# A change to a kernel

A Trainium2 kernel in Tile for eight cores. Each change is traced through the code before it is run; then its result is given, and at the end why.

## The reference

~~~python
import jax, jax.numpy as jnp
from jax import lax
import numpy as np
D_MODEL = 1024
BATCH = 1
SEQ = 1024
DEPTH = 2
N_MIXERS = 2
N_LAYERS_A = (DEPTH + N_MIXERS - 1) // N_MIXERS
N_LAYERS_B = DEPTH // N_MIXERS
LRU_WIDTH = D_MODEL
LRU_HEADS = 4
LRU_HEAD_DIM = LRU_WIDTH // LRU_HEADS
CONV_WIDTH = 4
LRU_C = 8.0
MIN_RAD = 0.9
MAX_RAD = 0.999
POOL_WINDOWS = (2, 4, 8, 16)
POOL_GROUPS = len(POOL_WINDOWS)
POOL_GROUP_DIM = D_MODEL // POOL_GROUPS
D_FF = 4 * D_MODEL
N_MOD = 6
EPS = 1e-6
kernel_name = "hybrid_rglru_multiscale_pool_adaln"
def rms_norm(x, g):
    xf = x.astype(jnp.float32)
    y = xf * lax.rsqrt(jnp.mean(xf * xf, axis=-1, keepdims=True) + EPS)
    return (y * g.astype(jnp.float32)).astype(x.dtype)
def modulate(h, shift, scale):
    return h * (1.0 + scale[:, None, :]) + shift[:, None, :]
def causal_depthwise_conv(x, w, b):
    s = x.shape[1]
    xp = jnp.pad(x, ((0, 0), (CONV_WIDTH - 1, 0), (0, 0)))
    y = xp[:, 0:s] * w[0]
    for k in range(1, CONV_WIDTH):
        y = y + xp[:, k:k + s] * w[k]
    return y + b
def _lru_combine(left, right):
    a1, b1 = left
    a2, b2 = right
    return a1 * a2, a2 * b1 + b2
def block_diag_linear(x, w, b):
    bsz, s, _ = x.shape
    xh = x.reshape(bsz, s, LRU_HEADS, LRU_HEAD_DIM)
    y = jnp.einsum("bshi,hij->bshj", xh, w) + b
    return y.reshape(bsz, s, LRU_WIDTH)
def rg_lru(x, w_a, b_a, w_x, b_x, lam):
    gate_r = jax.nn.sigmoid(block_diag_linear(x, w_a, b_a)).astype(jnp.float32)
    gate_i = jax.nn.sigmoid(block_diag_linear(x, w_x, b_x)).astype(jnp.float32)
    log_a = LRU_C * gate_r * jax.nn.log_sigmoid(lam.astype(jnp.float32))
    a = jnp.exp(log_a)
    mult = jnp.sqrt(-jnp.expm1(2.0 * log_a))
    u = mult * (gate_i * x.astype(jnp.float32))
    _, h = lax.associative_scan(_lru_combine, (a, u), axis=1)
    return h.astype(x.dtype)
def recurrent_mixer(h, w_y, b_y, w_in, b_in, conv_w, conv_b, w_a, b_a, w_x, b_x, lam, w_out, b_out):
    gate_branch = jax.nn.gelu(jnp.einsum("bsd,dw->bsw", h, w_y) + b_y)
    xr = jnp.einsum("bsd,dw->bsw", h, w_in) + b_in
    xr = causal_depthwise_conv(xr, conv_w, conv_b)
    xr = rg_lru(xr, w_a, b_a, w_x, b_x, lam)
    return jnp.einsum("bsw,wd->bsd", xr * gate_branch, w_out) + b_out
def pool_mixer(h, w_pool, pool_scale):
    bsz, s, _ = h.shape
    hf = h.astype(jnp.float32)
    counts = jnp.arange(1, s + 1, dtype=jnp.float32)
    outs = []
    for g, win in enumerate(POOL_WINDOWS):
        xg = hf[..., g * POOL_GROUP_DIM:(g + 1) * POOL_GROUP_DIM]
        cs = jnp.cumsum(xg, axis=1)
        cs_lag = jnp.pad(cs, ((0, 0), (win, 0), (0, 0)))[:, :s]
        mean = (cs - cs_lag) / jnp.minimum(counts, float(win))[None, :, None]
        outs.append(mean - xg)
    pooled = jnp.stack(outs, axis=2).astype(h.dtype)
    mixed = jnp.einsum("bsgi,gij->bsgj", pooled, w_pool).reshape(bsz, s, D_MODEL)
    return mixed * pool_scale
def sq_relu_mlp(h, w1, w2):
    u = jax.nn.relu(jnp.einsum("bsd,df->bsf", h, w1))
    return jnp.einsum("bsf,fd->bsd", u * u, w2)
def setup_float32(seed: int = 0) -> dict:
    key = jax.random.key(0)
    ks = jax.random.split(key, 26)
    f32 = jnp.float32
    nrm = lambda k, shape, s: (jax.random.normal(k, shape, f32) * s)
    d, w, hd, na, nb = D_MODEL, LRU_WIDTH, LRU_HEAD_DIM, N_LAYERS_A, N_LAYERS_B
    rad = jnp.sqrt(jax.random.uniform(ks[15], (na, w), f32, MIN_RAD ** 2, MAX_RAD ** 2))
    return {
        "x": nrm(ks[0], (BATCH, SEQ, d), 1.0),
        "c": nrm(ks[1], (BATCH, d), 1.0),
        "w_mod": nrm(ks[2], (DEPTH, d, N_MOD * d), 0.5 * d ** -0.5),
        "b_mod": nrm(ks[3], (DEPTH, N_MOD * d), 0.02),
        "norm_mix_g": 1.0 + nrm(ks[4], (DEPTH, d), 0.05),
        "norm_ffn_g": 1.0 + nrm(ks[5], (DEPTH, d), 0.05),
        "lru_w_y": nrm(ks[6], (na, d, w), d ** -0.5),
        "lru_b_y": nrm(ks[7], (na, w), 0.02),
        "lru_w_in": nrm(ks[8], (na, d, w), d ** -0.5),
        "lru_b_in": nrm(ks[9], (na, w), 0.02),
        "lru_conv_w": nrm(ks[10], (na, CONV_WIDTH, w), CONV_WIDTH ** -0.5),
        "lru_conv_b": nrm(ks[11], (na, w), 0.02),
        "lru_w_a": nrm(ks[12], (na, LRU_HEADS, hd, hd), hd ** -0.5),
        "lru_b_a": nrm(ks[13], (na, LRU_HEADS, hd), 0.02),
        "lru_w_x": nrm(ks[14], (na, LRU_HEADS, hd, hd), hd ** -0.5),
        "lru_b_x": nrm(ks[16], (na, LRU_HEADS, hd), 0.02),
        "lru_lambda": jnp.log(rad) - jnp.log1p(-rad),
        "lru_w_out": nrm(ks[17], (na, w, d), w ** -0.5),
        "lru_b_out": nrm(ks[18], (na, d), 0.02),
        "pool_w": nrm(ks[19], (nb, POOL_GROUPS, POOL_GROUP_DIM, POOL_GROUP_DIM), POOL_GROUP_DIM ** -0.5),
        "pool_scale": 1.0 + nrm(ks[20], (nb, d), 0.1),
        "ffn_w1": nrm(ks[21], (DEPTH, d, D_FF), d ** -0.5),
        "ffn_w2": nrm(ks[22], (DEPTH, D_FF, d), D_FF ** -0.5),
        "final_norm_g": 1.0 + nrm(ks[23], (d,), 0.05),
    }
def reference_float32(x, c, w_mod, b_mod, norm_mix_g, norm_ffn_g, lru_w_y, lru_b_y, lru_w_in, lru_b_in,
              lru_conv_w, lru_conv_b, lru_w_a, lru_b_a, lru_w_x, lru_b_x, lru_lambda, lru_w_out,
              lru_b_out, pool_w, pool_scale, ffn_w1, ffn_w2, final_norm_g):
    cond = jax.nn.silu(c)
    for i in range(DEPTH):
        mod = jnp.einsum("bd,de->be", cond, w_mod[i]) + b_mod[i]
        sh_m, sc_m, gt_m, sh_f, sc_f, gt_f = jnp.split(mod, N_MOD, axis=-1)
        h = modulate(rms_norm(x, norm_mix_g[i]), sh_m, sc_m)
        j = i // N_MIXERS
        if i % N_MIXERS == 0:
            y = recurrent_mixer(h, lru_w_y[j], lru_b_y[j], lru_w_in[j], lru_b_in[j],
                                lru_conv_w[j], lru_conv_b[j], lru_w_a[j], lru_b_a[j],
                                lru_w_x[j], lru_b_x[j], lru_lambda[j], lru_w_out[j], lru_b_out[j])
        else:
            y = pool_mixer(h, pool_w[j], pool_scale[j])
        x = x + gt_m[:, None, :] * y
        h = modulate(rms_norm(x, norm_ffn_g[i]), sh_f, sc_f)
        x = x + gt_f[:, None, :] * sq_relu_mlp(h, ffn_w1[i], ffn_w2[i])
    return rms_norm(x, final_norm_g)
_drawn_inputs = setup_float32
def setup_float32(seed=0):
    import zlib
    import numpy as np
    out = dict(_drawn_inputs(seed))
    spreads = {}
    factors = {'norm_mix_g': 3.223,
     'lru_b_y': 8.0,
     'lru_b_in': 5.359,
     'lru_conv_b': 5.288,
     'lru_b_a': 8.0,
     'lru_b_x': 8.0,
     'lru_b_out': 8.0,
     'norm_ffn_g': 3.31,
     'pool_scale': 3.232}
    for name, (base, spread) in spreads.items():
        noise = np.random.default_rng([zlib.crc32(name.encode()), seed]).standard_normal(out[name].shape)
        drawn = base * np.exp(spread * noise) if base else spread * noise
        out[name] = __import__('jax').numpy.asarray(drawn.astype(out[name].dtype))
    for name, factor in factors.items():
        out[name] = (out[name] * factor).astype(out[name].dtype)
    return out
def setup_inputs():
    return {k: jnp.asarray(v).astype(jnp.bfloat16) for k, v in setup_float32(0).items()}
def reference(**inputs):
    out = reference_float32(**{k: v.astype(jnp.float32) for k, v in inputs.items()})
    return jax.tree.map(lambda v: v.astype(jnp.bfloat16), out)
~~~

## The kernel

This version passes the check below. Parts that the changes do not touch are left out, as marked.

~~~python
import numpy as np
import ml_dtypes
from concourse import mybir
import concourse.bass as bass
from concourse.libnrt import get_dma_mask_from_physical, logical_to_physical_core_id, PhysicalAddress
F32 = mybir.dt.float32
BF = mybir.dt.bfloat16
ALU = mybir.AluOpType
ACT = mybir.ActivationFunctionType
EPS = 1e-6
WINS = (2, 4, 8, 16)
def input_shard_spec():
    h = "hbm"
    return {
        "lru_w_y": (None, None, h), "lru_w_in": (None, None, h),
        "lru_b_y": (None, h), "lru_b_in": (None, h),
        "lru_conv_w": (None, None, h), "lru_conv_b": (None, h),
        "lru_w_a": (None, h, None, None), "lru_w_x": (None, h, None, None),
        "lru_b_a": (None, h, None), "lru_b_x": (None, h, None),
        "lru_lambda": (None, h), "lru_w_out": (None, h, None),
        "ffn_w1": (None, None, h), "ffn_w2": (None, h, None),
    }
# ... lines 23 to 48 left out
def kernel(tc, ins, outs):
    nc = tc.nc
    out = outs[0]
    POOL = mybir.EngineType.Pool
    EO = {POOL, mybir.EngineType.PE, mybir.EngineType.Activation, mybir.EngineType.DVE}
# ... lines 54 to 57 left out
    pid = nc.sync.partition_id()
# ... lines 59 to 61 left out
    with es:
# ... lines 63 to 68 left out
        V, S, G, PE = nc.vector, nc.scalar, nc.gpsimd, nc.tensor
        def mm(name="mm"):
            return pp.tile([128, 512], F32, name=name, tag="mm")
        def sm(name="sm"):
            return ps.tile([128, 512], F32, name=name, tag="sm")
        def T(shape, dt, name, tag=None):
            return cp.tile(shape, dt, name=name, tag=tag or name)
        SYNC = mybir.DependencyInfo(mybir.DependencyClass.Sync, mybir.DependencyReason.DATA)
        issued = []
        pace = [4]
        def load(dst, src):
            i = nc.sync.dma_start(out=dst, in_=src)
            if len(issued) >= pace[0]:
                tc.add_manual_dep(i.ins, issued[-pace[0]], SYNC, reason="load pacing")
            issued.append(i.ins.name)
            return i
        def after(i, depth):
            issued.extend([i.ins.name] * depth)
            pace[0] = depth
        def load_split(dst, src, n):
            k = dst.shape[1] // n
            for i in range(n):
                load(dst[:, i * k:(i + 1) * k], src[:, i * k:(i + 1) * k])
        rows1 = T([8, 256], F32, "rows1")
        rows2 = T([32, 128], F32, "rows2")
# ... lines 94 to 96 left out
        idf = T([128, 128], F32, "idf")
        G.memset(idf[:], 0.0)
        G.affine_select(out=idf[:], in_=idf[:], compare_op=ALU.not_equal, fill=1.0, base=0,
                        pattern=[[-1, 128]], channel_multiplier=1)
# ... lines 101 to 104 left out
        def table(func):
            S.activation(dum[:], dum[:], func)
        lamr = T([4, 128], BF, "lamr")
        S.dma_start(out=lamr[:], in_=ins["lru_lambda"].rearrange("l (t p) -> (l t) p", p=128))
# ... lines 109 to 121 left out
        G.dma_start(out=bm1[:], in_=ins["b_mod"][0:1, bass.ds(gpid * 256, 256)])
        for i in range(2):
            G.dma_start(out=xt[i], in_=ins["x"][0, bass.ds(gbase + i * 128, 128), :])
        G.dma_start(out=xh[:], in_=ins["x"][0, bass.ds((gbase + 1020) % 1024, 4), :])
        cst = T([128, 32], F32, "cst")
        nc.sync.dma_start(out=cst[:], in_=cst_d[bass.ds(pid, 1), :, :].rearrange("r p c -> (r p) c"))
        prmA = T([24, 128], BF, "prmA")
        prmB = T([44, 128], BF, "prmB")
        def rows_load(tile, srcs):
            a = 0
            for n, src in srcs:
                G.dma_start(out=tile[a:a + n, :], in_=src)
                a += n
# ... lines 135 to 141 left out
        def load_w1(l, hfs=(0, 1), ks=range(8)):
            if hfs[0] == 0:
                w1[l] = wp.tile([128, 8, 2048], BF, name=f"w1_{l}", tag="wff")
            v = ins["ffn_w1"][l].rearrange("(k p) f -> p k f", p=128)
            for hf in hfs:
                for i in ks:
                    load(w1[l][:, i, hf * 1024:(hf + 1) * 1024], v[:, i, hf * 1024:(hf + 1) * 1024])
        def load_w2(l, lo, hi):
            if lo == 0:
                w2[l] = wp.tile([128, 16, 1024], BF, name=f"w2_{l}", tag="wff")
            v = ins["ffn_w2"][l].rearrange("(k p) f -> p k f", p=128)
            for i in range(lo, hi):
                load(w2[l][:, i:i + 1], v[:, i:i + 1])
        idb = T([128, 128], BF, "idb")
        V.tensor_copy(idb[:], idf[:])
        wps0 = [None]
        def warm(n):
            w_ = sm("warm")
            for i in range(n):
                PE.matmul(w_[:, 0:128], lhsT=ones[:], rhs=ones[:], start=True, stop=True)
        with tc.collective(replica_groups=[list(range(8))],
# ... lines 163 to 218 left out
            wmm = wp.tile([128, 8, 1280], BF, name="wmm", tag="wff")
# ... lines 220 to 229 left out
            inc = cc.remote_dma_broadcast_einops(rows1[:], mrow[:], remote_sem=sems[0], repeat="R p f -> S (R p) f")
            cc.wait_inc(sems[0], inc, acquire=[rows1[:]])
            rows_load(prmB, (
                (4, ins["lru_b_a"].rearrange("l h (t p) -> (l h t) p", p=128)),
# ... lines 234 to 244 left out
            def halo_tr():
                for d in range(8):
                    PE.transpose(hxb[:, d, :], xh[:, d * 128:(d + 1) * 128], idb[0:4, 0:4])
            def halo_st():
                for d in range(8):
                    PE.matmul(hsp[:, 0:4], lhsT=ones[:], rhs=hsq[:, d, :], start=d == 0, stop=d == 7)
# ... lines 251 to 256 left out
            def rt_tr(i):
                for d in range(8):
                    rtb = rts[d // 4][:].bitcast(BF).rearrange("p (a c) -> p a c", a=4)
                    PE.transpose(rtb[:, d % 4, i * 128:(i + 1) * 128], xt[i][:, d * 128:(d + 1) * 128], idb[:])
# ... lines 261 to 281 left out
            def ht_tr(i):
                for d in (0, 4, 1, 5, 2, 6, 3, 7):
                    PE.transpose(htb[d // 4][:, d % 4, i * 128:(i + 1) * 128], xn[i][:, d * 128:(d + 1) * 128], idb[:])
# ... lines 285 to 293 left out
            def diag(q):
                V.tensor_scalar(dg[:, q, :], idb[:], PA[:, 4 + q:5 + q], None, ALU.mult)
# ... lines 296 to 310 left out
            PA = T([128, 24], F32, "PA")
# ... lines 312 to 317 left out
            for fp in range(2):
# ... lines 319 to 330 left out
                if fp == 0:
                    ppb = sm("ppb")
                    PE.transpose(ppb[:].bitcast(BF)[:, 0:44], prmB[:], idb[0:44, 0:44])
                    PB = T([128, 44], F32, "PB")
# ... lines 335 to 342 left out
            def wy_mm(f):
                p_ = mm("yg")
                for k in range(8):
                    PE.matmul(p_[:, 0:256], lhsT=wy[:, k, f * 128:(f + 1) * 128], rhs=hT[:, k, 4:260], start=k == 0, stop=k == 7)
                ygp.append(p_)
            xc = T([128, 4, 256], BF, "xc")
            def conv(f):
                p_ = mm("cv") if f < 2 else sm("cv2")
                for k in range(4):
                    PE.matmul(p_[:, 0:256], lhsT=dg[:, k * 4 + f, :], rhs=xr[:, f, 1 + k:257 + k], start=k == 0, stop=k == 3)
                V.tensor_scalar(xc[:, f, :], p_[:, 0:256], PA[:, 20 + f:21 + f], None, ALU.add)
# ... lines 354 to 360 left out
            def gate(f):
                hh, jt = f // 2, f % 2
                p_ = mm("gate")
                for g, w in enumerate((wa, wx)):
                    for it in range(2):
                        PE.matmul(p_[:, g * 256:g * 256 + 256], lhsT=w[:, 2 * hh + it, jt * 128:(jt + 1) * 128],
                                  rhs=xc[:, 2 * hh + it, :], start=it == 0, stop=it == 1)
                S.activation(thr[:, f, :], p_[:, 0:256], ACT.Tanh, bias=bah[:, f:f + 1], scale=0.5, accum_out=thsum[:, f:f + 1])
                S.activation(thi[:, f, :], p_[:, 256:512], ACT.Tanh, bias=bah[:, 4 + f:5 + f], scale=0.5)
            def gate_v(f):
                V.tensor_scalar(thr[:, f, :], thr[:, f, :], 1.0, k2[:, f:f + 1], ALU.add, ALU.mult)
                V.scalar_tensor_tensor(out=uu[:, f, :], in0=thi[:, f, :], scalar=1.0, in1=xc[:, f, :], op0=ALU.add, op1=ALU.mult)
            def head(hh):
                hs_ = slice(2 * hh, 2 * hh + 2)
                S.activation(tl[:, hs_, :], thr[:, hs_, :], ACT.Tanh, scale=-0.5)
                S.activation(av[:, hs_, :], thr[:, hs_, :], ACT.Exp)
            def head_u(hh):
                hs_ = slice(2 * hh, 2 * hh + 2)
                V.scalar_tensor_tensor(out=uu[:, hs_, :], in0=av[:, hs_, :], scalar=1.0, in1=uu[:, hs_, :], op0=ALU.add, op1=ALU.mult)
# ... lines 380 to 398 left out
            P_ = T([128, 4, 256], BF, "P_", tag="xn1")
            def prods(f):
                V.tensor_tensor_scan(P_[:, f, :], av[:, f, :], zcol[:].broadcast_to([128, 256]), 1.0, ALU.mult, ALU.add)
# ... lines 402 to 405 left out
            def mod_mm(q0, n):
                mp = sm("mp")
                for q in range(n):
                    for k in range(8):
                        PE.matmul(mp[:, q:q + 1], lhsT=wmm[:, k, (q0 + q) * 128:(q0 + q + 1) * 128], rhs=condT[:, k:k + 1], start=k == 0, stop=k == 7)
                return mp
            def mod_rows(q0, n, bias, rows, sem, mp):
                if q0 == 0:
                    ms = T([128, n], F32, f"ms{q0}")
# ... lines 415 to 422 left out
                inc = cc.remote_dma_broadcast_einops(rows[:], mr[:], remote_sem=sem, repeat="R q p -> S (R q) p")
                cc.wait_inc(sem, inc, acquire=[rows[:]])
            for hh in range(2):
                S.activation(tl[:, 2 * hh:2 * hh + 2, :], tl[:, 2 * hh:2 * hh + 2, :], ACT.Sqrt)
            mod_rows(0, 4, bm2, rows2, sems[2], mod_mm(0, 4))
            warm(46)
            G.tensor_tensor(uu[:, 1, :], uu[:, 1, :], tl[:, 1, :], ALU.mult)
            G.tensor_tensor(uu[:, 3, :], uu[:, 3, :], tl[:, 3, :], ALU.mult)
            V.tensor_tensor(uu[:, 0, :], uu[:, 0, :], tl[:, 0, :], ALU.mult)
            G.tensor_tensor(uu[:, 2, :], uu[:, 2, :], tl[:, 2, :], ALU.mult)
            for f in (0, 1, 3, 2):
                V.tensor_tensor_scan(tl[:, f, :], av[:, f, :], uu[:, f, :], 0.0, ALU.mult, ALU.add)
            V.tensor_copy(snd[:, 4:8].unsqueeze(2), tl[:, :, 255:256])
            prods(2)
            pt = sm("pt")
            PE.transpose(pt[0:8, 0:128], snd[:], idf[:])
            prow = T([8, 128], F32, "prow")
            gl = T([128, 4, 256], BF, "gl", tag="gl")
            for f in range(4):
                S.activation(gl[:, f, :], ygp[f][:, 0:256], ACT.Gelu_apprx_tanh, bias=PB[:, 8 + f:9 + f])
            prow_i = V.tensor_copy(prow[:], pt[0:8, 0:128])
            prods(3)
            V.tensor_tensor(tl[:, 0, :], tl[:, 0, :], gl[:, 0, :], ALU.mult)
            G.tensor_tensor(P_[:, 0, :], P_[:, 0, :], gl[:, 0, :], ALU.mult)
            G.tensor_tensor(tl[:, 1, :], tl[:, 1, :], gl[:, 1, :], ALU.mult)
            after(prow_i, 4)
            for i in range(4):
                load(wmm[:, 2 * i:2 * i + 2, 512:1280], wmv[1, :, 2 * i:2 * i + 2, bass.ds(pid * 768, 768)])
            load_w1(0, (1,), range(2))
            inc = cc.remote_dma_broadcast_einops(pfx[:], prow[:], remote_sem=sems[1], repeat="R q p -> S (R q) p")
            cc.wait_inc(sems[1], inc, acquire=[pfx[:]])
            for f in range(1, 4):
                G.tensor_tensor(P_[:, f, :], P_[:, f, :], gl[:, f, :], ALU.mult)
            table(ACT.Sqrt)
            qr_f = T([128, 8, 256], BF, "qr_f", tag="xtt")
            qr_l = T([128, 2, 1024], BF, "qr_l", tag="wm1")
            zh = T([16, 1024], BF, "zh")
            ev = T([128, 8, 1024], BF, "ev", tag="ev")
            mp2 = sm("mp2")
            PE.transpose(mp2[:, 0:32], rows2[:], idf[0:32, 0:32])
            warm(20)
            for i in range(4):
                G.memset(ev[:, 2 * i:2 * i + 2, :].bitcast(F32), 0.0)
            G.memset(qr_l[:].bitcast(F32), 0.0)
            pb = sm("pb")
            PE.transpose(pb[:, 0:64], pfx[:], idf[0:64, 0:64])
            warm(14)
            pbv = pb[:, 0:64].rearrange("p (r q) -> p q r", q=8)
            Am = T([128, 4, 8], F32, "Am")
            Em = T([128, 4, 8], F32, "Em")
            def cb(a, b):
                return cst[:, a:b].unsqueeze(1).broadcast_to([128, 4, 8])
            V.tensor_tensor(Am[:], pbv[:, 0:4, :], cb(0, 8), ALU.mult)
            V.tensor_tensor(Am[:], Am[:], cb(8, 16), ALU.add)
            V.tensor_tensor(Em[:], pbv[:, 4:8, :], cb(16, 24), ALU.mult)
            hin = T([128, 4, 8], F32, "hin")
            V.tensor_tensor_scan(hin[:].rearrange("p q r -> p (q r)"), Am[:].rearrange("p q r -> p (q r)"),
                                 Em[:].rearrange("p q r -> p (q r)"), 0.0, ALU.mult, ALU.add)
            yv = T([128, 4, 256], BF, "yv", tag="xn0")
            def yvf(f):
                V.scalar_tensor_tensor(out=yv[:, f, :], in0=P_[:, f, :], scalar=hin[:, f, 7:8], in1=tl[:, f, :], op0=ALU.mult, op1=ALU.add)
            for f in range(4):
                if f > 1:
                    V.tensor_tensor(tl[:, f, :], tl[:, f, :], gl[:, f, :], ALU.mult)
                yvf(f)
            mt2 = T([128, 32], F32, "mt2")
            V.tensor_copy(mt2[:], mp2[:, 0:32])
            gtm0, shf0, scf0, gtf0 = (mt2[:, 8 * i:8 * i + 8] for i in range(4))
            Af = [T([128, 8], F32, f"Af{l}") for l in range(2)]
            shb = [T([128, 8], BF, f"shb{l}") for l in range(2)]
            def ffn_mod(l, sc, sh):
                V.scalar_tensor_tensor(out=Af[l][:], in0=sc, scalar=1.0, in1=PB[:, 12 + 8 * l:20 + 8 * l], op0=ALU.add, op1=ALU.mult)
                V.tensor_copy(shb[l][:], sh)
            ffn_mod(0, scf0, shf0)
            gbo = T([128, 8], F32, "gbo")
            V.scalar_tensor_tensor(out=gbo[:], in0=gtm0, scalar=0.5, in1=PB[:, 28:36], op0=ALU.mult, op1=ALU.mult)
            gth = T([128, 8], F32, "gth")
            V.tensor_scalar(gth[:], gtm0, 0.5, None, ALU.mult)
            loc = [sems[7]]
            def sibling(arm, dst, src, sem):
                peer = int(arm) ^ 1
                pa = PhysicalAddress.from_phys(peer)
                mask = get_dma_mask_from_physical(int(arm), peer)
                cc.remote_dma(dst, src, remote_sem=sem, local_sem=loc[0], pid=pa.pnc, routing_id=pa.rid, dma_engine_mask=mask)
            def pair_send(dst, src, sem):
                for arm in tc.SwitchCoreId([POOL], n=128):
                    sibling(arm, dst, src, sem)
                cc.wait_inc(sem, 16, acquire=[dst])
            xA = T([128, 8, 258], BF, "xA", tag="thr")
            sqb = T([128, 8, 256], BF, "sqb", tag="thi")
# ... lines 513 to 515 left out
            def wop(d):
                o = (d % 4) // 2 * 256
                return wps[2 * (d // 4) + d % 2][:, o:o + 256]
# ... lines 519 to 524 left out
            def qmd(d):
                src = wop(d)
                if d % 2 == 0 or d == 7:
                    return S.activation(qm[:, d, :], src, ACT.Identity, scale=gth[:, d:d + 1], bias=gbo[:, d:d + 1])
                else:
                    return V.tensor_scalar(qm[:, d, :], src, gth[:, d:d + 1], gbo[:, d:d + 1], ALU.mult, ALU.add)
            for i in range(4):
                qmd(2 * i)
                qlast = qmd(2 * i + 1)
                pair_send(qr_m[i][:], qm[:, 2 * i:2 * i + 2, :], sems[3 + i])
            cc.wait_inc(sems[7], 64, acquire_for_writing=[qm[:]])
            for d in (4, 6):
                G.tensor_tensor(x1[:, d:d + 2, :], xTb[:, d:d + 2, :], qm[:, d:d + 2, :], ALU.add)
# ... lines 538 to 542 left out
            def norm_x(d, l):
                S.activation(xA[:, d, 0:256], x1[:, d, :], ACT.Copy, scale=Af[l][:, d:d + 1])
            def norm_sq(d, c=0, eng="GGGGVVSS"):
                if eng[d] == "G":
                    G.tensor_tensor(sqb[:, d, c:256], x1[:, d, c:256], x1[:, d, c:256], ALU.mult)
                elif eng[d] == "V":
                    V.tensor_tensor(sqb[:, d, c:256], x1[:, d, c:256], x1[:, d, c:256], ALU.mult)
                else:
                    S.activation(sqb[:, d, c:256], x1[:, d, c:256], ACT.Square)
# ... lines 552 to 554 left out
            def ffn_up(l, extra=None):
                s_ = rot.tile([128, 256], F32, name="s_", tag="s_", bufs=1)
                NG = 5
                grp = [mm("up") for _ in range(NG)]
                stp = sm("stp")
                def stat(k):
                    PE.matmul(stp[:, 0:256], lhsT=ones[:], rhs=sqb[:, k, :], start=k == 0, stop=k == 1)
# ... lines 562 to 565 left out
                def second():
                    while pend:
                        f, t_ = pend.pop()
                        if f % 2:
                            S.activation(t_[:], t_[:], ACT.Relu)
                            S.activation(us[:, f, :], t_[:], ACT.Square)
                        else:
                            V.scalar_tensor_tensor(out=us[:, f, :], in0=t_[:], scalar=0.0, in1=t_[:], op0=ALU.max, op1=ALU.mult)
                def evac(f, p_):
                    S.copy(cv[l][:, f:f + 1], p_[:, 256:257])
                    t_ = rot.tile([128, 256], BF, name="t_", tag="t_", bufs=3)
                    V.scalar_tensor_tensor(out=t_[:], in0=s_[:], scalar=cv[l][:, f:f + 1], in1=p_[:, 0:256], op0=ALU.mult, op1=ALU.add)
                    second()
                    pend.append((f, t_))
                for k in range(8):
                    for f in range(NG):
                        PE.matmul(grp[f][:, 0:257], lhsT=w1[l][:, k, f * 128:(f + 1) * 128], rhs=xA[:, k, 0:257], start=k == 0, stop=k == 7)
                    if k == 7 - l:
                        stat(0)
                        stat(1)
                mse = rot.tile([128, 256], F32, name="mse", tag="mse", bufs=1)
                mses[0] = mse
                V.tensor_scalar(mse[:], stp[:, 0:256], 1.0 / 1024, EPS, ALU.mult, ALU.add)
                S.activation(s_[:], mse[:], ACT.Sqrt)
                for f in range(NG):
                    evac(f, grp[f])
                for f in range(NG, 16):
                    p_ = mm("up2")
                    for k in range(8):
                        PE.matmul(p_[:, 0:257], lhsT=w1[l][:, k, f * 128:(f + 1) * 128], rhs=xA[:, k, 0:257], start=k == 0, stop=k == 7)
                    evac(f, p_)
                    if extra is not None:
                        extra(f)
                second()
                return mse
        gbc = T([128, 1024], BF, "gbc", tag="xh")
        bandG = T([128, 4, 256], BF, "bandG", tag="xn1")
        bandA = T([128, 4, 256], BF, "bandA", tag="xn2")
        bfx = T([128, 4, 32], BF, "bfx")
        wpl = T([128, 8, 256], BF, "wpl")
        after(qlast, 4)
        load_w1(0, (1,), range(2, 8))
        load_w2(0, 0, 16)
        with tc.collective(replica_groups=[list(range(8))], shared_outs=[rows3[:], qr_f[:], qr_l[:], zh[:], ev[:]], sems=24) as cc1:
            cc = cc1
            sf, sz, sl_, sg = list(cc.sems[0:5]), cc.sems[5], list(cc.sems[6:10]) + [cc.sems[19]], list(cc.sems[10:18])
            lf, lz, lq, lg = cc.sems[20:24]
            loc[0] = lf
            for d in range(8):
# ... lines 615 to 618 left out
            load(gbc[:], ins["final_norm_g"][:].partition_broadcast(128))
            load(bandG[:], band_d[:, :, :])
            load(bfx[:], first_d[bass.ds(pid, 1), :, :, :].rearrange("r p g c -> (r p) g c"))
            load(wpl[:], ins["pool_w"][0].rearrange("g (i p) j -> p (g i) j", p=128))
            pace[0] = 3
            load_w1(1)
            for d in range(8):
                norm_sq(d, eng="GGVSVVSS")
            mt3 = T([128, 48], F32, "mt3")
            shm1, scm1, gtm1, shf1, scf1, gtf1 = (mt3[:, 8 * i:8 * i + 8] for i in range(6))
            A1 = T([128, 8], F32, "A1")
            gs1 = T([128, 8], F32, "gs1")
            wpA = wpl
            g_hi = T([48, 128], BF, "g_hi", tag="prmB")
            g_lo = T([48, 128], BF, "g_lo", tag="prmA")
            def layer1_mod(f):
                if f == 6:
                    mod_rows(4, 6, bm3, rows3, cc.sems[18], mp1)
                if f != 13:
                    return
                mp3 = sm("mp3")
                PE.transpose(mp3[:, 0:48], rows3[:], idf[0:48, 0:48])
                V.tensor_copy(mt3[:], mp3[:, 0:48])
# ... lines 642 to 649 left out
            r2 = rot.tile([128, 256], F32, name="r2", tag="jk", bufs=1)
# ... lines 651 to 654 left out
            def arrive(ds):
                for d in ds:
                    V.tensor_tensor(xb2[:, d, :], x1[:, d, :], qr_f[:, d, :], ALU.add)
                    S.activation(sqb[:, d, :], xb2[:, d, :], ACT.Square)
            def arrive2(ds):
                for d in ds:
                    V.tensor_tensor(x2[:, d, :], x1[:, d, :], qr_f[:, d, :], ALU.add)
            pieces = ((0, 1), (2, 3), (4, 5), (6,), (7,))
            for i, ds in enumerate(pieces):
# ... lines 664 to 677 left out
                if i:
                    if i < 4:
                        arrive(pieces[i - 1])
                    if i < 3:
                        arrive2(pieces[i - 1])
            cc.wait_inc(lf, 16 * len(pieces), acquire_for_writing=[qf[:]])
            sst = sm("sst")
            gps = []
            zps = [[mm("z") for _ in range(2)] for _ in range(2)]
            def zmm(g):
                for tt in range(2):
                    for i in range(2):
                        PE.matmul(zps[tt][g // 2][:, (g % 2) * 256:(g % 2) * 256 + 256], lhsT=xb2[:, 2 * g + i, tt * 128:(tt + 1) * 128],
                                  rhs=wpA[:, 2 * g + i, :], start=i == 0, stop=i == 1)
            zs = [T([128, 1024], BF, f"zs{tt}", tag=("xr", "xc")[tt]) for tt in range(2)]
            zmm(0)
            zmm(1)
            S.copy(zs[0][:, 0:512], zps[0][0][:])
            V.tensor_copy(zs[1][:, 0:512], zps[1][0][:])
            zmm(2)
            def sstm(ds):
                for d in ds:
                    for tt in range(2):
                        PE.matmul(sst[:, tt:tt + 1], lhsT=sqb[:, d, tt * 128:(tt + 1) * 128], rhs=ones[:, 0:1],
                                  start=d == 0 and tt == 0, stop=d == 7, skip_group_check=True)
            sstm(range(6))
            arrive((6,))
            gtb = T([128, 1024], F32, "gtb", tag="tl")
            for half in range(2):
                gp = mm("gp")
                for t in range(4):
                    R = 40 + 4 * half + t
                    for i, part in enumerate((g_hi, g_lo)):
                        PE.matmul(gp[:, t * 128:(t + 1) * 128], lhsT=idb[0:48, R:R + 1].broadcast_to([48, 128]), rhs=part[:], start=i == 0, stop=i == 1)
                gps.append(gp)
            arrive((7,))
            V.tensor_copy(zs[1][:, 512:768], zps[1][1][:, 0:256])
            S.copy(zs[0][:, 512:768], zps[0][1][:, 0:256])
            for d in range(4, 8):
                G.tensor_tensor(x2[:, d, :], x1[:, d, :], qr_f[:, d, :], ALU.add)
            sstm((6, 7))
            zmm(3)
            rst = T([128, 2], F32, "rst")
            V.tensor_scalar(rst[:], sst[:, 0:2], 1.0 / 1024, EPS, ALU.mult, ALU.add)
            S.activation(rst[:], rst[:], ACT.Sqrt)
            V.reciprocal(rst[:], rst[:])
            V.tensor_scalar(bandA[:], bandA[:], rst[:, 0:1], None, ALU.mult)
            for tt in range(2):
                S.copy(zs[tt][:, 768:1024], zps[tt][1][:, 256:512])
            zhs = T([128, 1024], BF, "zhs", tag="gl")
            G.tensor_scalar(zhs[96:128, :], zs[1][96:128, :], rst[96:128, 1:2], None, ALU.mult)
            V.tensor_scalar(bandG[:, :, 0:128], bandG[:, :, 0:128], rst[:, 1:2], None, ALU.mult)
            for half in range(2):
                S.copy(gtb[:, half * 512:(half + 1) * 512], gps[half][:])
            for arm in tc.SwitchCoreId([POOL], n=128):
                r = arm.logical % 8
                tgt = logical_to_physical_core_id(arm.logical - r + (r + 2) % 8, arm.node_id_4)
                pa = PhysicalAddress.from_phys(tgt)
                zmask = get_dma_mask_from_physical(int(arm), tgt)
                cc.remote_dma(zh[:], zhs[112:128, :], remote_sem=sz, local_sem=lz, pid=pa.pnc, routing_id=pa.rid, dma_engine_mask=zmask)
                cc.wait_inc(lz, bin(zmask).count("1"), acquire_for_writing=[zhs[112:128, :]])
                src = logical_to_physical_core_id(arm.logical - r + (r + 6) % 8, arm.node_id_4)
                cc.wait_inc(sz, bin(get_dma_mask_from_physical(src, int(arm))).count("1"), acquire=[zh[:]])
            x3 = x1
            pos = []
            for jp in range(4):
                p_ = mm("po")
                pos.append(p_)
                for tt in (0, 1):
                    for a in range(2):
                        jt = 2 * jp + a
                        js = slice(jt * 128, (jt + 1) * 128)
                        if tt:
                            PE.matmul(p_[:, a * 256 + 128:a * 256 + 256], lhsT=zs[1][:, js], rhs=bandG[:, jp, 0:128], start=False, stop=True, skip_group_check=True)
                        else:
                            PE.matmul(p_[:, a * 256:a * 256 + 256], lhsT=zs[0][:, js], rhs=bandA[:, jp, :], start=a == 0, stop=False, skip_group_check=True)
            V.tensor_copy(xA[:, :, 256:257], shb[1][:].unsqueeze(2))
            hp = sm("hp")
            for jt in range(8):
                PE.matmul(hp[:, jt * 16:jt * 16 + 16], lhsT=zh[:, jt * 128:(jt + 1) * 128], rhs=bfx[0:16, jt // 2, 16:32], start=True, stop=True, skip_group_check=True)
            warm(14)
            hq = T([128, 8, 16], F32, "hq")
            def edge(ds, v):
                return v[:, ds].unsqueeze(2).broadcast_to([128, 4, 16])
            for d in range(8):
                xi = V.scalar_tensor_tensor(out=x3[:, d, :], in0=pos[d // 2][:, (d % 2) * 256:(d % 2) * 256 + 256], scalar=gs1[:, d:d + 1], in1=x2[:, d, :], op0=ALU.mult, op1=ALU.add)
                if d == 5:
                    after(xi, 4)
                S.activation(xA[:, d, 16:256], x3[:, d, 16:256], ACT.Copy, scale=Af[1][:, d:d + 1])
                if d % 4 == 3:
                    ds = slice(d - 3, d + 1)
                    if d == 3:
                        V.tensor_tensor(hq[:], hp[:, 0:128].rearrange("p (d c) -> p d c", c=16), gs1[:].unsqueeze(2).broadcast_to([128, 8, 16]), ALU.mult)
                    V.tensor_tensor(x3[:, ds, 0:16], x3[:, ds, 0:16], hq[:, ds], ALU.add)
                    V.tensor_tensor(xA[:, ds, 0:16], x3[:, ds, 0:16], edge(ds, Af[1]), ALU.mult)
# ... lines 773 to 809 left out
            def down(i):
                tt, c0, n = parts[i]
                sl = slice(c0, c0 + n)
                p_ = mm("dn1")
                for f in range(16):
                    PE.matmul(p_[:, 0:n], lhsT=us[:, f, tt * 128:(tt + 1) * 128], rhs=w2[1][:, f, sl], start=f == 0, stop=f == 15)
                ev_ = V.scalar_tensor_tensor(out=q1[:, tt, sl], in0=p_[:, 0:n], scalar=rt1[:, tt:tt + 1], in1=gtb[:, sl], op0=ALU.mult, op1=ALU.mult)
                for arm in tc.SwitchCoreId([POOL], n=128):
                    pr = slice(64, 128) if arm.logical % 2 == 0 else slice(0, 64)
                    sibling(arm, qr_l[pr, tt, sl], q1[pr, tt, sl], sl_[i])
                cc.wait_inc(sl_[i], 16, acquire=[qr_l[:, tt, sl]])
                return ev_
            def own(i):
                tt, c0, n = parts[i]
                sl = slice(c0, c0 + n)
                V.tensor_tensor(x4[tt][:, sl], xtm[:, tt, sl], q1[:, tt, sl], ALU.add)
            def recv(i):
                tt, c0, n = parts[i]
                sl = slice(c0, c0 + n)
                V.tensor_tensor(x4[tt][:, sl], x4[tt][:, sl], qr_l[:, tt, sl], ALU.add)
                jk = T([128, 512], BF, "jkk", tag="gl") if i < 4 else T([128, 128], BF, "jk4", tag="prmB")
                if i == 4:
                    V.scalar_tensor_tensor(out=jk[:, 0:n], in0=x4[tt][:, sl], scalar=1.0, in1=x4[tt][:, sl], op0=ALU.mult, op1=ALU.mult, accum_out=fs[:, tt, i % 2 * 2 + i // 4:i % 2 * 2 + i // 4 + 1])
                else:
                    S.activation(jk[:, 0:n], x4[tt][:, sl], ACT.Square, accum_out=fs[:, tt, i % 2 * 2:i % 2 * 2 + 1])
            def premul(tt, half):
                hsl = slice(half * 512, half * 512 + 512)
                G.tensor_tensor(x4[tt][:, hsl], x4[tt][:, hsl], gbc[:, hsl], ALU.mult)
            def rstd(tt):
                V.reduce_sum(fr[:, tt:tt + 1], fs[:, tt, :], axis=mybir.AxisListType.X)
                S.activation(fr[:, tt:tt + 1], fr[:, tt:tt + 1], ACT.Sqrt, scale=1.0 / 1024, bias=epst[:])
                V.reciprocal(fr[:, tt:tt + 1], fr[:, tt:tt + 1])
            def scaled(tt, half):
                hsl = slice(half * 512, half * 512 + 512)
                S.activation(fo[:, tt, hsl], x4[tt][:, hsl], ACT.Copy, scale=fr[:, tt:tt + 1])
            def gather(tt):
                for arm in tc.SwitchCoreId([POOL], n=128):
# ... lines 847 to 851 left out
                    if r:
                        mask = get_dma_mask_from_physical(int(arm), phys[0])
                        cc.remote_dma(ev[pr, 2 * j + tt, :], fo[pr, tt, :], remote_sem=sg[4 * tt + j], local_sem=lg, pid=pa.pnc, routing_id=pa.rid, dma_engine_mask=mask)
                        if tt:
                            cc.wait_inc(lg, 2 * bin(mask).count("1"), acquire_for_writing=[fo[pr, :, :]])
                    else:
                        for q in range(4):
                            n = sum(bin(get_dma_mask_from_physical(phys[2 * q + e], int(arm))).count("1") for e in range(2) if 2 * q + e)
                            cc.wait_inc(sg[4 * tt + q], n, acquire=[ev[:, 2 * q + tt, :]])
            def store(tt, gate=None):
                def put(out, in_):
                    i = nc.sync.dma_start(out=out, in_=in_)
                    if gate is not None:
                        tc.add_manual_dep(i.ins, gate.ins.name, SYNC, reason="the last exchange goes first")
                with tc.If(pid == 0):
                    put(out=ov[0:64, tt, :], in_=fo[0:64, tt, :])
                    put(out=ov[64:128, tt, :], in_=ev[64:128, tt, :])
                    for q in range(1, 4):
                        put(out=ov[:, 2 * q + tt, :], in_=ev[:, 2 * q + tt, :])
# ... lines 871 to 874 left out
            premul(0, 0)
            own(1)
            recv(1)
            premul(0, 1)
            rstd(0)
            scaled(0, 0)
            scaled(0, 1)
            down(2)
            gather(0)
            own(2)
            recv(2)
            down(3)
            gate4 = down(4)
            cc.wait_inc(lq, 16 * len(parts), acquire_for_writing=[q1[:]])
            store(0, gate4)
            premul(1, 0)
            own(3)
            recv(3)
            own(4)
            recv(4)
            rstd(1)
            scaled(1, 0)
            V.scalar_tensor_tensor(out=fo[:, 1, 512:1024], in0=x4[1][:, 512:1024], scalar=fr[:, 1:2], in1=gbc[:, 512:1024], op0=ALU.mult, op1=ALU.mult)
            gather(1)
            store(1)
~~~

## The check

Each version is built for the chip and then run in the instruction-level simulator with its race detector on. The run must end, and the outputs must be finite and agree with the reference within bounds. A version can fail by a data race, a semaphore race, a deadlock, NaN or inf, wrong values, a read of memory that it has not written, or a refusal by the build. The simulator fills memory that was never written with NaN and refuses most reads of bytes that still belong to an earlier tile. Tile gives a tile its slot at its first write; tiles of one tag take their slots in the order in which the code first writes them, while other ready work may be reordered; a deadlock over slots is found when the kernel is built. The race detector takes semaphore waits and drains, with what follows from them, as order. Queue order serves between TensorE's matmuls and transposes, except in the row-tile case below; on another engine it does not order a compute instruction's write after an earlier compute instruction's read, whatever the distance. It also counts as data races, when nothing orders them, two engines on one PSUM bank and 32-partition quadrant, reads included; two matmuls from different row tiles of one tiling mode into one bank and quadrant; and two Pool instructions in which different Q7 cores both read or both write the same 16 partitions, the cores being counted from each operand's start partition. A wait on an engine's compute instruction covers its earlier compute instructions. Most reads of SBUF or PSUM bytes last written under another tensor's name are refused, padding included.

## Change 1, to the kernel above

~~~diff
--- before.py
+++ after.py
@@ -436,6 +436,8 @@
             prods(2)
             pt = sm("pt")
             PE.transpose(pt[0:8, 0:128], snd[:], idf[:])
+            mp2 = sm("mp2")
+            PE.transpose(mp2[:, 0:32], rows2[:], idf[0:32, 0:32])
             prow = T([8, 128], F32, "prow")
             gl = T([128, 4, 256], BF, "gl", tag="gl")
             for f in range(4):
@@ -443,6 +445,20 @@
             prow_i = V.tensor_copy(prow[:], pt[0:8, 0:128])
             prods(3)
             V.tensor_tensor(tl[:, 0, :], tl[:, 0, :], gl[:, 0, :], ALU.mult)
+            mt2 = T([128, 32], F32, "mt2")
+            V.tensor_copy(mt2[:], mp2[:, 0:32])
+            gtm0, shf0, scf0, gtf0 = (mt2[:, 8 * i:8 * i + 8] for i in range(4))
+            Af = [T([128, 8], F32, f"Af{l}") for l in range(2)]
+            shb = [T([128, 8], BF, f"shb{l}") for l in range(2)]
+            def ffn_mod(l, sc, sh):
+                V.scalar_tensor_tensor(out=Af[l][:], in0=sc, scalar=1.0, in1=PB[:, 12 + 8 * l:20 + 8 * l], op0=ALU.add, op1=ALU.mult)
+                V.tensor_copy(shb[l][:], sh)
+            ffn_mod(0, scf0, shf0)
+            gbo = T([128, 8], F32, "gbo")
+            V.scalar_tensor_tensor(out=gbo[:], in0=gtm0, scalar=0.5, in1=PB[:, 28:36], op0=ALU.mult, op1=ALU.mult)
+            gth = T([128, 8], F32, "gth")
+            V.tensor_scalar(gth[:], gtm0, 0.5, None, ALU.mult)
+            V.tensor_tensor(tl[:, 2, :], tl[:, 2, :], gl[:, 2, :], ALU.mult)
             G.tensor_tensor(P_[:, 0, :], P_[:, 0, :], gl[:, 0, :], ALU.mult)
             G.tensor_tensor(tl[:, 1, :], tl[:, 1, :], gl[:, 1, :], ALU.mult)
             after(prow_i, 4)
@@ -456,17 +472,15 @@
             table(ACT.Sqrt)
             qr_f = T([128, 8, 256], BF, "qr_f", tag="xtt")
             qr_l = T([128, 2, 1024], BF, "qr_l", tag="wm1")
-            zh = T([16, 1024], BF, "zh")
+            zh = T([16, 1026], BF, "zh")
             ev = T([128, 8, 1024], BF, "ev", tag="ev")
-            mp2 = sm("mp2")
-            PE.transpose(mp2[:, 0:32], rows2[:], idf[0:32, 0:32])
             warm(20)
             for i in range(4):
                 G.memset(ev[:, 2 * i:2 * i + 2, :].bitcast(F32), 0.0)
             G.memset(qr_l[:].bitcast(F32), 0.0)
             pb = sm("pb")
             PE.transpose(pb[:, 0:64], pfx[:], idf[0:64, 0:64])
-            warm(14)
+            warm(21)
             pbv = pb[:, 0:64].rearrange("p (r q) -> p q r", q=8)
             Am = T([128, 4, 8], F32, "Am")
             Em = T([128, 4, 8], F32, "Em")
@@ -482,22 +496,9 @@
             def yvf(f):
                 V.scalar_tensor_tensor(out=yv[:, f, :], in0=P_[:, f, :], scalar=hin[:, f, 7:8], in1=tl[:, f, :], op0=ALU.mult, op1=ALU.add)
             for f in range(4):
-                if f > 1:
+                if f == 3:
                     V.tensor_tensor(tl[:, f, :], tl[:, f, :], gl[:, f, :], ALU.mult)
                 yvf(f)
-            mt2 = T([128, 32], F32, "mt2")
-            V.tensor_copy(mt2[:], mp2[:, 0:32])
-            gtm0, shf0, scf0, gtf0 = (mt2[:, 8 * i:8 * i + 8] for i in range(4))
-            Af = [T([128, 8], F32, f"Af{l}") for l in range(2)]
-            shb = [T([128, 8], BF, f"shb{l}") for l in range(2)]
-            def ffn_mod(l, sc, sh):
-                V.scalar_tensor_tensor(out=Af[l][:], in0=sc, scalar=1.0, in1=PB[:, 12 + 8 * l:20 + 8 * l], op0=ALU.add, op1=ALU.mult)
-                V.tensor_copy(shb[l][:], sh)
-            ffn_mod(0, scf0, shf0)
-            gbo = T([128, 8], F32, "gbo")
-            V.scalar_tensor_tensor(out=gbo[:], in0=gtm0, scalar=0.5, in1=PB[:, 28:36], op0=ALU.mult, op1=ALU.mult)
-            gth = T([128, 8], F32, "gth")
-            V.tensor_scalar(gth[:], gtm0, 0.5, None, ALU.mult)
             loc = [sems[7]]
             def sibling(arm, dst, src, sem):
                 peer = int(arm) ^ 1
@@ -585,10 +586,10 @@
                         stat(1)
                 mse = rot.tile([128, 256], F32, name="mse", tag="mse", bufs=1)
                 mses[0] = mse
-                V.tensor_scalar(mse[:], stp[:, 0:256], 1.0 / 1024, EPS, ALU.mult, ALU.add)
-                S.activation(s_[:], mse[:], ACT.Sqrt)
+                S.activation(s_[:], stp[:, 0:256], ACT.Sqrt, scale=1.0 / 1024, bias=epst[:])
                 for f in range(NG):
                     evac(f, grp[f])
+                V.tensor_scalar(mse[:], stp[:, 0:256], 1.0 / 1024, EPS, ALU.mult, ALU.add)
                 for f in range(NG, 16):
                     p_ = mm("up2")
                     for k in range(8):
@@ -623,7 +624,7 @@
             pace[0] = 3
             load_w1(1)
             for d in range(8):
-                norm_sq(d, eng="GGVSVVSS")
+                norm_sq(d, eng="GGVSVVSV")
             mt3 = T([128, 48], F32, "mt3")
             shm1, scm1, gtm1, shf1, scf1, gtf1 = (mt3[:, 8 * i:8 * i + 8] for i in range(6))
             A1 = T([128, 8], F32, "A1")
@@ -689,12 +690,14 @@
                     for i in range(2):
                         PE.matmul(zps[tt][g // 2][:, (g % 2) * 256:(g % 2) * 256 + 256], lhsT=xb2[:, 2 * g + i, tt * 128:(tt + 1) * 128],
                                   rhs=wpA[:, 2 * g + i, :], start=i == 0, stop=i == 1)
-            zs = [T([128, 1024], BF, f"zs{tt}", tag=("xr", "xc")[tt]) for tt in range(2)]
+            zs = [T([128, 1024 + 2 * tt], BF, f"zs{tt}", tag=("xc", "xr")[tt]) for tt in range(2)]
             zmm(0)
             zmm(1)
             S.copy(zs[0][:, 0:512], zps[0][0][:])
             V.tensor_copy(zs[1][:, 0:512], zps[1][0][:])
             zmm(2)
+            for tt in range(2):
+                S.copy(zs[tt][:, 512:768], zps[tt][1][:, 0:256])
             def sstm(ds):
                 for d in ds:
                     for tt in range(2):
@@ -711,22 +714,19 @@
                         PE.matmul(gp[:, t * 128:(t + 1) * 128], lhsT=idb[0:48, R:R + 1].broadcast_to([48, 128]), rhs=part[:], start=i == 0, stop=i == 1)
                 gps.append(gp)
             arrive((7,))
-            V.tensor_copy(zs[1][:, 512:768], zps[1][1][:, 0:256])
-            S.copy(zs[0][:, 512:768], zps[0][1][:, 0:256])
+            zmm(3)
+            sstm((6, 7))
             for d in range(4, 8):
                 G.tensor_tensor(x2[:, d, :], x1[:, d, :], qr_f[:, d, :], ALU.add)
-            sstm((6, 7))
-            zmm(3)
             rst = T([128, 2], F32, "rst")
-            V.tensor_scalar(rst[:], sst[:, 0:2], 1.0 / 1024, EPS, ALU.mult, ALU.add)
-            S.activation(rst[:], rst[:], ACT.Sqrt)
+            V.tensor_copy(zs[1][:, 768:1024], zps[1][1][:, 256:512])
+            S.activation(rst[:], sst[:, 0:2], ACT.Sqrt, scale=1.0 / 1024, bias=epst[:])
+            S.copy(zs[0][:, 768:1024], zps[0][1][:, 256:512])
             V.reciprocal(rst[:], rst[:])
-            V.tensor_scalar(bandA[:], bandA[:], rst[:, 0:1], None, ALU.mult)
-            for tt in range(2):
-                S.copy(zs[tt][:, 768:1024], zps[tt][1][:, 256:512])
-            zhs = T([128, 1024], BF, "zhs", tag="gl")
-            G.tensor_scalar(zhs[96:128, :], zs[1][96:128, :], rst[96:128, 1:2], None, ALU.mult)
-            V.tensor_scalar(bandG[:, :, 0:128], bandG[:, :, 0:128], rst[:, 1:2], None, ALU.mult)
+            V.tensor_copy(zs[1][:, 1024:1026], rst[:, 1:2].broadcast_to([128, 2]))
+            for gs_ in (slice(0, 1), slice(1, 4)):
+                V.tensor_scalar(bandA[:, gs_], bandA[:, gs_], rst[:, 0:1], None, ALU.mult)
+                V.tensor_scalar(bandG[:, gs_, 0:128], bandG[:, gs_, 0:128], rst[:, 1:2], None, ALU.mult)
             for half in range(2):
                 S.copy(gtb[:, half * 512:(half + 1) * 512], gps[half][:])
             for arm in tc.SwitchCoreId([POOL], n=128):
@@ -734,10 +734,12 @@
                 tgt = logical_to_physical_core_id(arm.logical - r + (r + 2) % 8, arm.node_id_4)
                 pa = PhysicalAddress.from_phys(tgt)
                 zmask = get_dma_mask_from_physical(int(arm), tgt)
-                cc.remote_dma(zh[:], zhs[112:128, :], remote_sem=sz, local_sem=lz, pid=pa.pnc, routing_id=pa.rid, dma_engine_mask=zmask)
-                cc.wait_inc(lz, bin(zmask).count("1"), acquire_for_writing=[zhs[112:128, :]])
+                cc.remote_dma(zh[:], zs[1][112:128, :], remote_sem=sz, local_sem=lz, pid=pa.pnc, routing_id=pa.rid, dma_engine_mask=zmask)
+                cc.wait_inc(lz, bin(zmask).count("1"), acquire_for_writing=[zs[1][112:128, :]])
                 src = logical_to_physical_core_id(arm.logical - r + (r + 6) % 8, arm.node_id_4)
                 cc.wait_inc(sz, bin(get_dma_mask_from_physical(src, int(arm))).count("1"), acquire=[zh[:]])
+            hb = T([16, 4, 16], BF, "hb", tag="prmA")
+            G.tensor_tensor(hb[:], bfx[0:16, :, 16:32], zh[:, 1024:1025].unsqueeze(2).broadcast_to([16, 4, 16]), ALU.mult)
             x3 = x1
             pos = []
             for jp in range(4):
@@ -754,7 +756,7 @@
             V.tensor_copy(xA[:, :, 256:257], shb[1][:].unsqueeze(2))
             hp = sm("hp")
             for jt in range(8):
-                PE.matmul(hp[:, jt * 16:jt * 16 + 16], lhsT=zh[:, jt * 128:(jt + 1) * 128], rhs=bfx[0:16, jt // 2, 16:32], start=True, stop=True, skip_group_check=True)
+                PE.matmul(hp[:, jt * 16:jt * 16 + 16], lhsT=zh[:, jt * 128:(jt + 1) * 128], rhs=hb[:, jt // 2, :], start=True, stop=True, skip_group_check=True)
             warm(14)
             hq = T([128, 8, 16], F32, "hq")
             def edge(ds, v):
@@ -884,13 +886,13 @@
             own(2)
             recv(2)
             down(3)
+            own(3)
             gate4 = down(4)
             cc.wait_inc(lq, 16 * len(parts), acquire_for_writing=[q1[:]])
             store(0, gate4)
             premul(1, 0)
-            own(3)
+            own(4)
             recv(3)
-            own(4)
             recv(4)
             rstd(1)
             scaled(1, 0)
~~~

### Trace

1. Hunks in order.
 - a: `mp2 = sm("mp2")` and its transpose of `rows2` move up to follow `pt` (tag "sm").
 - b: `mt2`, `Af`, `shb`, `ffn_mod`, `gbo`, `gth` move up behind `prods(3)`, and the multiply of `tl[:, 2, :]` moves with them.
 - c: `zh` grows to [16, 1026]; the old `mp2` place goes; `warm(14)` becomes 21.
 - d: the `yv` loop multiplies only f == 3; the old `mt2` block goes.
 - e: `s_` comes from `stp` by Sqrt with `epst`; `mse` is written after five `evac` calls.
 - f: `norm_sq` d=7 goes from S to V.
 - g: `zs` tags swap, and zs[1] becomes 1026 wide; the copies of 512:768 go early, both on S.
 - h: `zmm(3)`, `sstm((6, 7))`, `rst`, the band scaling and the 768:1024 copies are reordered; `zhs` (tag "gl") goes; `rst` is stored in zs[1] columns 1024:1026.
 - i: the remote DMA sends `zs[1][112:128, :]`; `hb` (tag "prmA") is new; `hp` reads `hb`.
 - j: `own(3)` and `own(4)` move up.

2. Hunk a: can the earlier `mp2` starve or deadlock the "sm" slots? Order before: `pt`, `mp2`, warm(20), `pb`, warm. Order after: `pt`, `mp2`, warm(20), `pb`, warm. The sequence of the tag is identical, and `mp2`'s reader, `V.tensor_copy(mt2[:], mp2[:, 0:32])`, now comes earlier, before `pb`'s readers. The slot frees sooner.

3. Does PE now wait on `rows2` ahead of work that `rows2` needs on another core? `rows2` is filled by `mod_rows(0, 4, bm2, rows2, sems[2], mod_mm(0, 4))`, called earlier; its matmuls precede both transposes on PE, and its Pool wait precedes the `uu` multiplies. The prefix message needs `pt`, whose transpose is issued before `mp2`'s, and `prow_i`, which precedes the `mt2` copy on V. No core needs a peer's later message to send `rows2`. The paced loads hang on `prow_i`, also ahead. No cycle is visible; part of `mod_rows` is left out.

4. Hunks b and d: are operands ready? `PB` is made in the `fp == 0` arm. `gl` for all four f is written by S before the multiplies. `tl[:, 2, :]` is multiplied by V once: the loop's condition changed from `f > 1` to `f == 3`, so f=0 is V, 1 is Pool, 2 is the new V line, 3 is the loop. `snd` took column 255 of `tl` earlier in program order. Each slice has one product, so `yv` is the same. `gbo`, `gth` and `Af[0]` still precede `qmd` and `norm_x`.

5. Hunk e: `S.activation(s_[:], stp[:, 0:256], ACT.Sqrt, scale=1.0 / 1024, bias=epst[:])` computes sqrt(sum/1024 + eps), as before. `epst` is made in a line left out; the printed `rstd` uses it as a Sqrt bias, but the place of definition is not shown. ACT and DVE both read `stp`'s bank now. Could they collide? The Trainium skill's PSUM page counts read against read as a collision. Both name the one tensor `stp`, and Tile serializes a same-bank pair of engines within a tensor; besides, V's `evac` ops read `s_` and precede `mse` on V, which is a semaphore chain from the ACT read to the DVE one.

6. Does anyone need `mse` sooner? `evac` reads `s_`, `cv` and `p_`. `extra(f)` and the return come after the moved line. `stp` is held through five `evac`s, none of which takes an "sm" tile. No slot wait arises from that.

7. Hunk f: the string "GGVSVVSV" gives d=7 to the `V` arm, writing the same `sqb[:, 7, 0:256]`. Legal SBUF operands.

8. Hunk g: do the sizes fit? `conv` reads `xr[:, f, 1 + k:257 + k]` up to 260, so xr holds at least 4*260*2 = 2080 bytes; zs[1] needs 1026*2 = 2052. zs[0] needs 2048, and `xc` is 4*256*2 = 2048. A tag takes its largest tile anyway. `zh` grows by 4 bytes.

9. Early copies of 512:768 against `zmm(3)`. g=2 and g=3 share bank `zps[tt][1]`. `zmm(3)` opens with start=True in columns 256:512, which clears bits of the whole bank, not data; g=2 has closed. S reads columns 0:256 before `zmm(3)` in program order, so its writes wait on those reads. After `zmm(3)`, V reads `zps[1][1]` and S `zps[0][1]`, two different tiles and banks. Clean.

10. `zmm(3)` needs xb2 d=6 and 7: `arrive((6,))` and `arrive((7,))` both precede it. `sst`: d=0, tt=0 starts; column 1's bit is then clear and is overwritten; d=7 still comes last. `rst` reads `sst` after `sstm((6, 7))`. Only ACT reads that bank now.

11. Are the band scalings complete? gs_ = 0:1 then 1:4 covers four windows once each. `bandA` takes rst column 0, `bandG[..., 0:128]` column 1. They are separate tags "xn2" and "xn1", so interleaving mixes nothing. `po` reads both later.

12. Who writes all 1026 columns of zs[1][112:128]? S or V writes 0:512, S 512:768, V 768:1024, and `V.tensor_copy(zs[1][:, 1024:1026], rst[:, 1:2].broadcast_to([128, 2]))` the last two, after `V.reciprocal`. All are under zs[1]'s name. The DMA has 16 rows of 1026 on both sides, so row count and mask counts are unchanged: `bin(zmask).count("1")` for the wait on `lz`.

13. Does the DMA in the arm wait on S and V rather than on Pool? `qm` is likewise written by S and V and sent from arms; Tile builds the dependencies from the tile accesses. Sends precede the wait on `sz`, so the ring of r to r+2 does not lock.

14. `hb` on Pool: out [16, 4, 16], `bfx[0:16, :, 16:32]` [16, 4, 16], and `zh[:, 1024:1025].unsqueeze(2)` [16, 1, 1] broadcast to [16, 4, 16]. All SBUF, all starting at partition 0, so only core 0's share. `acquire=[zh[:]]` precedes it. Slot "prmA": 128 bytes against 256; the former tenant `g_lo` is last read by `gp` matmuls, issued before. The 16 rows by 64 elements are wholly written before PE reads them.

15. Are values kept? Before: sum over tokens p of (z*rst)[p]*bfx[p]. Now z[p]*(bfx*rst)[p], with the sender's own rst in the same row. rst rounds to bf16 once more, about 0.4% at worst on a 16-column edge term. Small against bf16 rounding elsewhere.

16. Does removing `zhs` leave a stale wait? `acquire_for_writing` now names `zs[1][112:128, :]`, matching the source. "gl" passes from `gl` to `jkk`.

17. Hunk j: `own(3)` reads q1 part 3, written by `down(3)` just above, and part of `x4[1]` in the second half, judged by n: `premul(1, 0)` covers 0:512, part 4 has 128 columns. `own(4)` follows `down(4)`; `recv(3)` and `recv(4)` still follow their own. `q1` is only read. The `parts` list itself is left out.

18. Weighing: no fault follows from the printed lines. The riskiest new access is the read of `zh[:, 1024:1025]`, closed by the copy into `zs[1][:, 1024:1026]` and `cc.wait_inc(sz, ..., acquire=[zh[:]])`. What remains open is the place of `epst`'s definition. Forecast: it passes.

Verdict before the run: it passes the check (chance of passing: 85 in 100).

### Result

The version passed the check.

## Why change 1 passed

A near version produced NaN or inf:

~~~text
concourse.bass_interp.WorkerFailure: Worker process crashed during simulation: 5 (exit code 1), 6 (exit code 1)
Worker 5 raised bass_rust.NonfiniteError: zs1_2591 has 1 nan elements, 0.0060916179337231965%
(The other workers' errors are in this exception's `raised`, and on stderr.)
~~~

From that version to this one:

~~~diff
--- before.py
+++ after.py
@@ -720,13 +720,12 @@
                 G.tensor_tensor(x2[:, d, :], x1[:, d, :], qr_f[:, d, :], ALU.add)
             rst = T([128, 2], F32, "rst")
-            zrs = zs[1][:, 1024:1026].bitcast(F32)
             V.tensor_copy(zs[1][:, 768:1024], zps[1][1][:, 256:512])
             S.activation(rst[:], sst[:, 0:2], ACT.Sqrt, scale=1.0 / 1024, bias=epst[:])
             S.copy(zs[0][:, 768:1024], zps[0][1][:, 256:512])
-            V.reciprocal(zrs, rst[:, 1:2])
-            V.reciprocal(rst[:, 0:1], rst[:, 0:1])
+            V.reciprocal(rst[:], rst[:])
+            V.tensor_copy(zs[1][:, 1024:1026], rst[:, 1:2].broadcast_to([128, 2]))
             for gs_ in (slice(0, 1), slice(1, 4)):
                 V.tensor_scalar(bandA[:, gs_], bandA[:, gs_], rst[:, 0:1], None, ALU.mult)
-                V.tensor_scalar(bandG[:, gs_, 0:128], bandG[:, gs_, 0:128], zrs, None, ALU.mult)
+                V.tensor_scalar(bandG[:, gs_, 0:128], bandG[:, gs_, 0:128], rst[:, 1:2], None, ALU.mult)
             for half in range(2):
                 S.copy(gtb[:, half * 512:(half + 1) * 512], gps[half][:])
@@ -741,5 +740,5 @@
                 cc.wait_inc(sz, bin(get_dma_mask_from_physical(src, int(arm))).count("1"), acquire=[zh[:]])
             hb = T([16, 4, 16], BF, "hb", tag="prmA")
-            G.tensor_scalar(hb[:], bfx[0:16, :, 16:32], zh[:, 1024:1026].bitcast(F32), None, ALU.mult)
+            G.tensor_tensor(hb[:], bfx[0:16, :, 16:32], zh[:, 1024:1025].unsqueeze(2).broadcast_to([16, 4, 16]), ALU.mult)
             x3 = x1
             pos = []
~~~

The riskiest spot is the column that carries each row's reciprocal inside a bf16 tile to another core. `V.tensor_copy(zs[1][:, 1024:1026], rst[:, 1:2].broadcast_to([128, 2]))` converts `rst` to bf16, so both columns hold a finite value when `rst` is finite, and `hb` reads column 1024 at that same dtype.

The near version wrote the fp32 reciprocal through `zs[1][:, 1024:1026].bitcast(F32)`. Each half of that word then stands in a tile declared bf16. The upper half is a sane bf16 number, but the lower 16 bits are arbitrary mantissa bits; with eight ones in the exponent field and a nonzero remainder they read as NaN.

The message fits: 1 NaN at 0.00609% gives 16416 elements, which is 16 times 1026, the size of `zs[1][112:128, :]` that `cc.remote_dma` sends. So the check likely fired on the send's source, read as bf16, though the message does not name the instruction. Only workers 5 and 6 are named, which suits a matter of bit patterns.

The deciding rule comes from the message and the code: the simulator judges bytes at the dtype in which they are read. Every column is written before the send, and `acquire=[zh[:]]` makes the read by `hb` wait for the arrival.

On a chip. No chip run of this version is shown, and a pass in the simulator leaves that open.

The trace in hindsight. The forecast was right. Step 12 decided it: all 1026 columns are written under the name of zs[1], the last two by the converting copy, and the last step names that same copy as the closing line. Step 15 adds that `rst` is rounded to bf16, but no step asks whether the stored bits could read as NaN, the failure of the near version. Two steps misstate a detail without harm to the forecast. Step 3 speaks of a Pool wait in `mod_rows`, but `cc.wait_inc` there only declares the count: it holds no engine, and later accesses of `rows2`, such as the transpose into `mp2`, wait for it. Step 17 says that `own(3)` reads part of `x4[1]`; it writes that part and reads `xtm` and `q1`. Step 5 rested on `epst`, defined in a line left out; step 3 partly on `mod_rows`, step 17 on `parts`. The pass settles those doubts for the simulator, along with the earlier `mp2` and the swapped tags. The trace named no fault.

To carry over. When a change packs an fp32 scalar into spare columns of a bf16 tile that is then sent, check that it is converted to bf16 and not stored through a bitcast, since the lower half of its bits can read as NaN.
